# Forgetting-attention and S5 transformer block step with Winograd-style feed-forward

A Trainium2 kernel in Tile, and a series of changes to it. Each change is traced through the code, then its result is given.

The kernel runs one block over 1,056 token columns: normalisation, an S5 mixer and attention, the output projection, a gate loop, and a feed-forward part with squared ReLU. In most of the projections and in the feed-forward part, each fp32 matmul operand is split, usually by ScalarE and VectorE or GpSimd, into a high and a low fp32r half, and three matmuls per product rebuild the precision in PSUM. The feed-forward replaces eight quadrant products by seven: the gate loop prepares the operand combinations `tb` from `ub`, sixteen up iterations write `gd`, and seven down groups accumulate into `pacc`, with an eighth group done directly through `ws`. SBUF pools open and close on a left and a right stack, PSUM pools are swapped by `psum`, and `accd`, `ed` and `gd` pass data through DRAM. The build derives the waits for data from the recorded reads and writes of each tile, and a slot goes to a tile at its first write, once an earlier holder has been released behind all its accessors.

## The inputs

The reference program's inputs, by name, type and shape:

~~~text
x_prompt: float32 [1, 1024, 1024]
x_sample: float32 [8, 4, 1024]
cache_k: float32 [1, 40, 128, 8, 64]
cache_v: float32 [1, 40, 128, 8, 64]
cache_logf: float32 [1, 40, 128, 8]
state_re: float32 [1, 8, 32, 64]
state_im: float32 [1, 8, 32, 64]
page_table: int32 [8, 4]
p_prompt: float32 [1, 1, 1024, 256]
p_sample: float32 [1, 8, 4, 256]
ln_in_g: float32 [1024]
ln_in_b: float32 [1024]
w_in: float32 [1, 1024, 2056]
b_f: float32 [1, 8]
lam_re: float32 [1, 32, 64]
lam_im: float32 [1, 32, 64]
log_dt: float32 [1, 32]
b_re: float32 [1, 32, 64, 16]
b_im: float32 [1, 32, 64, 16]
c_re: float32 [1, 32, 16, 64]
c_im: float32 [1, 32, 16, 64]
d_skip: float32 [1, 32, 16]
w_glu: float32 [1, 512, 512]
b_glu: float32 [1, 512]
w_out: float32 [1, 1024, 1024]
ln1_g: float32 [1, 1024]
ln1_b: float32 [1, 1024]
w_up: float32 [1, 1024, 4096]
w_down: float32 [1, 4096, 1024]
w_pe: float32 [1, 256, 1024]
w_pg: float32 [1, 1024, 1024]
b_pg: float32 [1, 1024]
ln2_g: float32 [1, 1024]
ln2_b: float32 [1, 1024]
~~~

## The kernel

This version passes the check below. Parts that the changes do not touch are left out, as marked.

~~~python
from contextlib import ExitStack
import numpy as np
import concourse.bass as bass
import concourse.tile as tile
from concourse import mybir
F32 = mybir.dt.float32
F32R = mybir.dt.float32r
I32 = mybir.dt.int32
U32 = mybir.dt.uint32
AF = mybir.ActivationFunctionType
ALU = mybir.AluOpType
AX = mybir.AxisListType
PSUM = bass.MemoryType.PSUM
DRAM = bass.MemoryType.DRAM
D = 1024
T = 1024
NS = 32
NT = T + NS
KD = D // 128
CH = NT // 3
HN = NT // 2
PC = NT // 4
H = 8
HD = 64
AW = 512
L = 8
NC = T // L
CB = NC + 8
NG = 32
GH = 16
FF = 4096
ALPHA = float(2.0 ** 0.25)
EPS = 1e-5
NEG = -1e30
TWO_PI = 6.283185307179586
MAGIC = 12582912.0
# ... lines 37 to 60 left out
def fox_s5_step(tc, a, o):
    nc = tc.nc
    V, S, G, PE, SY = nc.vector, nc.scalar, nc.gpsimd, nc.tensor, nc.sync
    ctx = ExitStack()
    def pool(name, bufs=1, stack=ctx, side="left", space=None):
        if space is DRAM:
            return stack.enter_context(tc.tile_pool(name=name, bufs=bufs, space=space))
        kw = {} if space is None else {"space": space}
        return stack.enter_context(tc.tile_pool(name=name, bufs=bufs, side=side, reuse_waits="tile", **kw))
    def tt(e, out, x, y, op):
        e.tensor_tensor(out, x, y, op=op)
    def ts(e, out, x, s1, op0, s2=None, op1=None):
        if op1 is None:
            e.tensor_scalar(out, x, s1, None, op0=op0)
        else:
            e.tensor_scalar(out, x, s1, s2, op0=op0, op1=op1)
    def stt(out, x, s, y, op0, op1):
        V.scalar_tensor_tensor(out=out, in0=x, scalar=s, in1=y, op0=op0, op1=op1)
    def f(x):
        return x.bitcast(F32)
    MUL, ADD, SUB, MAX, MIN = ALU.mult, ALU.add, ALU.subtract, ALU.max, ALU.min
# ... lines 82 to 84 left out
    cur = {}
    def psum(name, **bufs):
        if cur:
            cur["ctx"].close()
        cur["ctx"] = ExitStack()
        cur["pool"] = pool(name, stack=cur["ctx"], space=PSUM)
        cur["bufs"] = bufs
    def bank2(name, tag="w"):
        return cur["pool"].tile([128, 2, 512], F32, tag=tag, name=name, bufs=cur["bufs"][tag])
    def bank(name="x", tag="b"):
        return cur["pool"].tile([128, 512], F32, tag=tag, name=name, bufs=cur["bufs"][tag])
    psum("psA", w=2, b=2, f=2)
    cst = cp.tile([128, OM], F32, name="cst")
    ident = cst[:, IDENT:IDENT + 128]
    hd = dp.tile([NT, D], F32, name="hd")
    qd = dp.tile([2, AW, NT], F32, name="qd")
    kkd = dp.tile([2, AW, NT], F32, name="kkd")
    vd = dp.tile([NT, AW], F32, name="vd")
    mixd = dp.tile([D, NT], F32, name="mixd")
    ud = dp.tile([4, 128, L * CB], F32, name="ud")
    yd = dp.tile([4, 128, L * CB], F32, name="yd")
    kd = dp.tile([NG, GH, 128], F32, name="kd")
    rld = dp.tile([H, T], F32, name="rld")
    mxd = dp.tile([H, 2, 8, 128], F32, name="mxd")
    cad = dp.tile([H, 10, T], F32, name="cad")
    pfd = dp.tile([8, H, 512], F32, name="pfd")
    lfd = dp.tile([8, H, 4], F32, name="lfd")
    w_in = a["w_in"][0]
    tiles = [(i * 128, 128) for i in range(8)] + [(T, NS)]
    mh = cp.tile([128, 1], F32, name="mh")
    V.memset(mh, -0.5)
    def tok_rows(prompt, sample, t0, r):
        return prompt[t0:t0 + r] if t0 < T else sample
    x_p, x_s = a["x_prompt"][0], a["x_sample"].rearrange("b t d -> (b t) d")
    def col128(vec, n, name, p=cp):
        t = p.tile([128, n], F32, name=name)
        SY.dma_start(out=t, in_=vec.rearrange("(k p) -> p k", p=128))
        return t
    def bcast(vec, name, p):
        t = p.tile([128, D], F32, name=name)
        SY.dma_start(out=t, in_=vec.rearrange("(o d) -> o d", o=1).broadcast_to([128, D]))
        return t
    def load_w(ap, nk=8, hi_eng=None):
        raw = wp.tile([128, nk, 128], F32, tag="raw", name="raw", bufs=2)
        SY.dma_start(out=raw, in_=ap.rearrange("(k p) c -> p k c", p=128))
        hi = wp.tile([128, nk, 128], F32R, tag="whi", name="whi", bufs=2)
        lo = wp.tile([128, nk, 128], F32R, tag="wlo", name="wlo", bufs=2)
        S.copy(hi, raw)
        tt(V, lo, raw, f(hi), SUB)
        return hi, lo
    def mm3(outs, w, x, nk):
        whi, wlo = w
        xhi, xlo = x
        for out, c0, n in outs:
            for k in range(nk):
                for i, (wt, xt) in enumerate(((whi, xhi), (whi, xlo), (wlo, xhi))):
                    PE.matmul(out, lhsT=wt[:, k], rhs=xt[:, k, c0:c0 + n],
                              start=(k == 0 and i == 0), stop=(k == nk - 1 and i == 2))
    def dense(w, x, nk, n=CH, last=CH):
        p2, p1 = bank2("mm2"), bank("mm1")
        mm3([(p2[:, 0, :n], 0, n), (p2[:, 1, :n], n, n), (p1[:, :last], 2 * n, last)], w, x, nk)
        return p2[:, :, :n], p1[:, :last]
    def ln_norm(p, halves, r):
        st = p.tile([128, 2, 6], F32, tag="lnst", name="st", bufs=3)
        for j, x in enumerate(halves):
            V.bn_stats(out=st[:r, j, :], in_=x)
        mv = p.tile([128, 2], F32, tag="lnmv", name="mv", bufs=3)
        V.bn_aggr(out=mv[:r], in_=st[:r])
        rs = p.tile([128, 1], F32, tag="lnrs", name="rs", bufs=3)
        ts(V, rs[:r], mv[:r, 1:2], EPS, ADD)
        tt(G, rs[:r], rs[:r], mh[:r], ALU.pow)
        nb = p.tile([128, 1], F32, tag="lnnb", name="nb", bufs=3)
        stt(nb[:r], mv[:r, 0:1], -1.0, rs[:r], MUL, MUL)
        return nb, rs
    hctx = ExitStack()
    hp = pool("hT", stack=hctx)
    hhi = hp.tile([128, KD, NT], F32R, name="hhi")
    hlo = hp.tile([128, KD, NT], F32R, name="hlo")
    with ExitStack() as st0:
        lp = pool("ln0", stack=st0, side="right")
        def load_x(i):
            t0, r = tiles[i]
            xt = lp.tile([128, D], F32, tag="x", name="xt", bufs=3)
            SY.dma_start(out=xt[:r], in_=tok_rows(x_p, x_s, t0, r))
            return xt
# ... lines 170 to 173 left out
        wvh = lp.tile([128, KD, AW], F32R, name="wvh")
        wvl = lp.tile([128, KD, AW], F32R, name="wvl")
        for k in range(0, KD, 2):
            raw = wp.tile([128, 2, AW], F32, tag="raw", name="rawv", bufs=2)
# ... lines 178 to 182 left out
        for i, (t0, r) in enumerate(tiles):
            xt = xts[i] if i < 3 else load_x(i)
            nb, rs = ln_norm(lp, [xt[:r, :512], xt[:r, 512:]], r)
            ht = lp.tile([128, D], F32, tag="h", name="ht", bufs=2)
# ... lines 187 to 200 left out
            vs = lp.tile([128, AW], F32, tag="v", name="vs", bufs=2)
# ... lines 202 to 213 left out
    with ExitStack() as st1:
        sc = pool("ssmc", stack=st1)
        sp = pool("ssm", 1, stack=st1, side="right")
        NP2 = 2 * HD
        def bc(x, shape, *axes):
            for ax in axes:
                x = x.unsqueeze(ax)
            return x.broadcast_to(shape)
        def small(name):
            return sc.tile([128, NG], F32, name=name)
        def flip(name="xps"):
            return bank(name, "f")
        lamt = sc.tile([64, 2, 64], F32, name="lamt")
# ... lines 227 to 231 left out
        lam = sc.tile([128, 2, NG], F32, name="lam")
# ... lines 233 to 236 left out
        def exp_acc(x, name):
            n, r, q = small(name + "n"), small(name + "r"), small(name + "q")
            ni = sc.tile([128, NG], I32, name=name + "i")
# ... lines 240 to 258 left out
        def wrap(x, name):
            n, r = small(name + "n"), small(name + "r")
            ts(V, n, x, 1.0 / TWO_PI, MUL, MAGIC, ADD)
            ts(V, n, n, MAGIC, SUB)
            stt(r, n, -C1, x, MUL, ADD)
            stt(r, n, -C2, r, MUL, ADD)
            stt(r, n, -C3, r, MUL, ADD)
            ts(V, r, r, 3.1415925, MIN, -3.1415925, MAX)
            return r
        hpi = sc.tile([128, 1], F32, name="hpi")
# ... lines 269 to 279 left out
        pr = sc.tile([128, 9, NG], F32, name="pr")
        pi = sc.tile([128, 9, NG], F32, name="pi")
# ... lines 282 to 285 left out
        ta = sc.tile([128, 4, NG], F32, name="ta")
# ... lines 287 to 311 left out
        bbr, bbi = (sc.tile(sh, F32, name=n) for n in ("bbr", "bbi"))
        bri = ep.tile([128, 2, NG, GH], F32, tag="e", name="bri")
        bre, bim = bri[:, 0], bri[:, 1]
        tc1 = ep.tile(sh, F32, tag="kt", name="tc1", bufs=1)
# ... lines 316 to 324 left out
        p1, p2 = (sc.tile([128, 9, NG], F32, name=n) for n in ("p1", "p2"))
        q1, q2 = (sc.tile([128, L, NG], F32, name=n) for n in ("q1", "q2"))
# ... lines 327 to 336 left out
        crr, cii = (sc.tile([128, NG, GH], F32, name=n) for n in ("crr", "cii"))
        for dst, nm in ((crr, "c_re"), (cii, "c_im")):
            ct = ep.tile([128, 4, 2, HD], F32, tag="e", name="ct")
# ... lines 340 to 345 left out
        h0 = sc.tile([128, 8, NG], F32, name="h0")
        h0w = sc.tile([128, 8, NG], F32, name="h0w")
        for dst, order in ((h0, ("state_re", "state_im")), (h0w, ("state_im", "state_re"))):
            t = ep.tile([128, 2, 2, HD], F32, tag="e", name="h0t")
# ... lines 350 to 355 left out
        fs = sc.tile([128, 8, NG], F32, name="fs")
        a4 = sc.tile([128, 2, NG], F32, name="a4")
# ... lines 358 to 364 left out
        hlast = sc.tile([128, NG], F32, name="hlast")
# ... lines 366 to 372 left out
        fr, fh, fl_ = (sc.tile([128, 16], F32, name=n) for n in ("fr", "fh_", "fl_"))
        fhr = sc.tile([128, 16], F32R, name="fhr")
        m8p = sc.tile([128, 16], F32, name="m8p")
# ... lines 376 to 384 left out
        def tables(m):
            tcos = sp.tile(sh, F32, tag="tcos", name="tcos")
            tsin = sp.tile(sh, F32, tag="tsin", name="tsin")
            q = slice(4 * m, 4 * m + 4)
            t1, t2 = (sp.tile(sh, F32, tag=n, name=n) for n in ("ra", "rb"))
            tt(V, t1, bc(fh[:, q], sh, 2), bc(iota, sh, 1), MUL)
            tt(V, t2, bc(fl_[:, q], sh, 2), bc(iota, sh, 1), MUL)
            n = sp.tile(sh, F32, tag="rc", name="rn")
# ... lines 393 to 402 left out
        dsk = sc.tile([128, 8], F32, name="dsk")
# ... lines 404 to 407 left out
        def operators(m):
            gs = slice(8 * m, 8 * m + 8)
            def outer(x, y, n):
                xb = x[:, gs].unsqueeze(2).broadcast_to([128, 8, n, GH])
                yb = y[:, :, gs].rearrange("p j g -> p g j").unsqueeze(3).broadcast_to([128, 8, n, GH])
                return xb, yb
            pt_ = sp.tile([128, 8, 9, GH], F32, tag="pts", name="pts", bufs=2)
            tmp = sp.tile([128, 8, 9, GH], F32, tag="cat", name="cat", bufs=1)
# ... lines 416 to 419 left out
            ab = sp.tile([128, 8, L, GH], F32, tag="ab", name="ab", bufs=1)
            abt = sp.tile([128, 8, L, GH], F32, tag="cat", name="abt", bufs=1)
# ... lines 422 to 424 left out
            q_ = sp.tile([128, 8, 128], F32, tag="qt", name="qt", bufs=2)
# ... lines 426 to 431 left out
            bs = sp.tile([128, 8, 32], F32, tag="bs", name="bs")
# ... lines 433 to 442 left out
            ks = sp.tile([128, 2, 128], F32, tag="ks", name="ks", bufs=1)
# ... lines 444 to 449 left out
            tp = sp.tile([128, 8, 128], F32, tag="toep", name="toep", bufs=2)
# ... lines 451 to 455 left out
        def chunks(w):
            for c in range(3):
                ps = bank("mmc", ptag[0])[:, :CH]
                mm3([(ps, c * CH, CH)], w, (hhi, hlo), KD)
                yield c, ps
        u_t = {}
        def project_u(m):
            w = load_w(w_in[:, 3 * AW + H + 128 * m:3 * AW + H + 128 * (m + 1)])
            us = sp.tile([128, L, CB], F32, tag="us", name="us", bufs=1)
# ... lines 465 to 473 left out
            ut = sp.tile([128, 8, CB], F32, tag="ut", name="ut", bufs=2)
# ... lines 475 to 478 left out
        def mixer(m):
            ut, q_, pt_, tp = u_t.pop(m), qt.pop(m), pts.pop(m), toep.pop(m)
            q4 = slice(4 * m, 4 * m + 4)
            xs = sp.tile([128, 4, 2, CB], F32, tag="xs", name="xs")
# ... lines 483 to 494 left out
            xa, xb, ra, rb = (sp.tile(sh, F32, tag=n, name=n) for n in ("xa", "xb", "ra", "rb"))
# ... lines 496 to 501 left out
            rm = sp.tile(sh, F32, tag="rc", name="rm")
# ... lines 503 to 509 left out
            hs = sp.tile([128, 4, 2, NC + 1], F32, tag="hs", name="hs")
            G.memset(hs[:, :, :, 0:1], 0.0)
            ha, hb = (sp.tile(sh, F32, tag=n, name=n) for n in ("ra", "rb"))
            ra, rb = (sp.tile(sh, F32, tag=n, name=n) for n in ("rc", "rd"))
# ... lines 514 to 525 left out
            yg = sp.tile([128, 8, CB], F32, tag="us", name="yg")
# ... lines 527 to 546 left out
        if True:
            rawf = sp.tile([128, KD, H], F32, tag="ra", name="rawf")
            SY.dma_start(out=rawf, in_=w_in[:, 3 * AW:3 * AW + H].rearrange("(k p) c -> p k c", p=128))
            wf = sp.tile([128, KD, 40], F32R, tag="xs", name="wf")
# ... lines 551 to 553 left out
            bf = sc.tile([8, 1], F32, name="bf")
            SY.dma_start(out=bf, in_=a["b_f"].rearrange("o h -> h o"))
            fx = ep.tile([8, 3, CH], F32, tag="e", name="fx")
# ... lines 557 to 568 left out
            A, B, C, Dd = (sp.tile([128, 72], F32, tag=t, name=n) for n, t in
# ... lines 570 to 585 left out
            lf = ep.tile([8, NT], F32, tag="e", name="lf")
# ... lines 587 to 597 left out
            one = sp.tile([8, T], F32, tag="qt", name="one", bufs=2)
            G.memset(one, 1.0)
            c_ = ep.tile([8, T], F32, tag="e", name="csum")
            V.tensor_tensor_scan(out=c_, data0=one, data1=lf[:, 0:T], initial=0.0, op0=MUL, op1=ADD)
            cx = ep.tile([128, T], F32R, tag="e", name="cx")
# ... lines 603 to 609 left out
        ks_t = cp.tile([128, 4, NS], F32, name="kst")
        qs_t = cp.tile([128, 4, NS], F32, name="qst")
        def project_k(m):
            w = load_w(w_in[:, AW + 128 * m:AW + 128 * (m + 1)])
            ke = ep.tile([128, NT], F32, tag="e", name="ke")
            for c, ps in chunks(w):
                cs_ = slice(c * CH, (c + 1) * CH)
                kh = ep.tile([128, CH], F32R, tag="eh", name="kh")
                kl = ep.tile([128, CH], F32R, tag="el", name="kl")
# ... lines 619 to 625 left out
            for u in range(3):
                kt = ep.tile([128, 4, 128], F32, tag="kt", name="kt", bufs=1)
# ... lines 628 to 638 left out
        def project_q(m):
            w = load_w(w_in[:, 128 * m:128 * (m + 1)])
            for c, ps in chunks(w):
                cs_ = slice(c * CH, (c + 1) * CH)
                qh = ep.tile([128, CH], F32R, tag="eh", name="qh")
                ql = ep.tile([128, CH], F32R, tag="el", name="ql")
                S.mul(qh, ps, -0.125)
                stt(ql, ps, -0.125, f(qh), MUL, SUB)
                SY.dma_start(out=qd[0, 128 * m:128 * m + 128, cs_], in_=f(qh))
                SY.dma_start(out=qd[1, 128 * m:128 * m + 128, cs_], in_=f(ql))
            tt(G, qs_t[:, m], f(qh[:, CH - NS:CH]), f(ql[:, CH - NS:CH]), ADD)
# ... lines 650 to 660 left out
        so = sc.tile([128, 3, 128], F32, name="so")
# ... lines 662 to 676 left out
    msk = ap_.tile([128, 512], F32, name="msk", bufs=1)
    G.memset(msk[:, 0:384], 0.0)
    G.tensor_copy(msk[:, 384:512], cst[:, TRI:TRI + 128])
    lsum = ap_.tile([128, H, 12], F32, name="lsum", bufs=1)
    def maxima(h):
        hs_ = slice(h * 64, h * 64 + 64)
        qa = aq_.tile([128, T], F32R, tag="qa", name="qa", bufs=3)
        qb = aq_.tile([128, T], F32R, tag="qb", name="qb", bufs=3)
        ka = aq_.tile([128, T], F32R, tag="ka", name="ka", bufs=3)
        kb = aq_.tile([128, T], F32R, tag="kb", name="kb", bufs=3)
# ... lines 687 to 694 left out
        nm = ap_.tile([128, 8], F32, tag="nm", name="nm")
        for i in range(8):
            W = 128 * (i + 1)
# ... lines 698 to 700 left out
            if nb == 2:
                nm1 = ap_.tile([128, 1], F32, tag="nm1", name="nm1")
# ... lines 703 to 719 left out
        mx = ap_.tile([8, 2, 128], F32R, tag="mx", name="mx")
# ... lines 721 to 725 left out
    def values(h):
        hs_ = slice(h * 64, h * 64 + 64)
        qa, qb, ka, kb = at.pop(h)
        vr = aq_.tile([128, 8, HD], F32, tag="vr", name="vr")
        SY.dma_start(out=vr, in_=vd[0:T].rearrange("(i p) c -> p i c", p=128)[:, :, hs_])
        vv = aq_.tile([128, 8, 2, HD], F32R, tag="vv", name="vv")
# ... lines 732 to 734 left out
        for j in range(8):
            q0 = 128 * j
            ps_ = {}
            for u, (lo, hi) in enumerate(((q0, 512), (max(q0, 512), T))):
# ... lines 739 to 746 left out
                pe = ap_.tile([128, 512], F32, tag="pe", name="pe", bufs=4)[:, 0:n]
                S.activation(out=pe, in_=ps, func=AF.Exp, scale=-1.0)
                ph = ap_.tile([128, 512], F32R, tag="ph", name="ph", bufs=4)[:, 0:n]
                V.tensor_copy(ph, pe)
                pl = ap_.tile([128, 512], F32R, tag="pl", name="pl", bufs=4)[:, 0:n]
                tt(G, pl, pe, f(ph), SUB)
                ps_[u] = (ph, pl)
            for u, (lo, hi) in enumerate(((q0, 512), (max(q0, 512), T))):
# ... lines 755 to 761 left out
                if j == last:
                    ol = ap_.tile([64, 512], F32, tag="ol", name="ol", bufs=1)
                    S.copy(ol, po[u][64:128])
                    oh = ap_.tile([64, 512], F32, tag="oh", name="oh")
# ... lines 766 to 770 left out
    def steps(n):
        for _ in range(n):
            next(ahead, None)
# ... lines 774 to 780 left out
    rl = ap_.tile([128, H, 8], F32, name="rl", bufs=1)
# ... lines 782 to 785 left out
    rlt = ap_.tile([64, 128], F32, name="rlt", bufs=1)
# ... lines 787 to 789 left out
    with ExitStack() as st1:
        bp = pool("smp", 2, stack=st1)
        om_c = bp.tile([128, 512], F32, name="om_c", bufs=1)
        SY.dma_start(out=om_c, in_=a["consts"][:, OM:END])
        pt32 = a["page_table"].rearrange("b p -> (b p)").bitcast(I32).rearrange("(n w) -> n w", w=2)[:, 0:1]
        idx = bp.tile([32, 1], I32, name="idx", bufs=1)
        SY.dma_start(out=idx, in_=pt32)
        idr = bp.tile([1, 32], I32, name="idr", bufs=1)
        SY.dma_start(out=idr, in_=pt32.rearrange("n w -> w n"))
        pf = bp.tile([32, 128, H], F32, name="pf", bufs=1)
# ... lines 800 to 802 left out
        pfh = bp.tile([32, H, 128], F32, name="pfh", bufs=1)
# ... lines 804 to 806 left out
        c_ = bp.tile([64, 516], F32, name="c_", bufs=1)
        SY.dma_start(out=c_[:, 0:512], in_=pfd.rearrange("b h t -> (b h) t"))
        SY.dma_start(out=c_[:, 512:516], in_=lfd.rearrange("b h t -> (b h) t"))
        on = bp.tile([64, 516], F32, name="on", bufs=1)
        G.memset(on, 1.0)
        cc = bp.tile([64, 516], F32, name="cc", bufs=1)
        V.tensor_tensor_scan(out=cc, data0=on, data1=c_, initial=0.0, op0=MUL, op1=ADD)
        nc_ = bp.tile([64, 516], F32, name="nc_", bufs=1)
        ts(V, nc_, cc, -1.0, MUL)
        qbd = bp.tile([128, 8, 4, 32], F32, name="qbd", bufs=1)
# ... lines 817 to 820 left out
        vsm = bp.tile([NS, AW], F32, name="vsm", bufs=1)
        SY.dma_start(out=vsm, in_=vd[T:NT])
        oT = bp.tile([128, 4, NS], F32, name="oT", bufs=1)
        for half in range(2):
            sel = cst[0:64, SEL + half * 128:SEL + half * 128 + 128]
            kTs = []
            for b4 in range(4):
                b = half * 4 + b4
                kT = bp.tile([128, 4, 4, 128], F32, tag="kT", name="kT", bufs=4)
                for g in range(4):
                    kp = bp.tile([128, AW], F32, tag="kp", name="kp", bufs=3)
# ... lines 832 to 859 left out
            cq = bp.tile([128, 4], F32, tag="cq", name="cq")
            tt(V, cq, pn[:, 4:8], cst[:, QM:QM + 4], MUL)
            cq1 = bp.tile([128, 1], F32, tag="cq1", name="cq1")
            V.tensor_reduce(out=cq1, in_=cq, axis=AX.X, op=ADD)
            p = bp.tile([128, 516], F32, tag="p", name="p")
            ts(V, p[:, 0:512], ps, cq1, ADD)
            stt(p[:, 512:516], pn[:, 0:4], cq1, cst[:, NM:NM + 4], ADD, ADD)
            nm = bp.tile([128, 1], F32, tag="nm", name="nm")
            V.tensor_reduce(out=nm, in_=p, axis=AX.X, op=MAX, negate=True)
            ll = bp.tile([128, 1], F32, tag="ll", name="ll")
# ... lines 870 to 872 left out
            pT = bp.tile([128, 4, 128], F32, tag="pT", name="pT", bufs=1)
# ... lines 874 to 877 left out
            pe = bp.tile([128, 8, 4], F32, tag="pe", name="pe")
# ... lines 879 to 882 left out
            pnT = bp.tile([32, 128], F32, tag="pnT", name="pnT")
            S.copy(pnT, t[0:32, 0:128])
            po = bank("po", "f")
            for g in range(5):
                for b4 in range(4):
# ... lines 888 to 892 left out
                    vp = bp.tile([128, AW], F32, tag="vp", name="vp", bufs=4)
# ... lines 894 to 899 left out
            om = bp.tile([128, AW], F32, tag="om", name="om", bufs=1)
# ... lines 901 to 907 left out
    with ExitStack() as st1:
        gp = pool("glu", stack=st1)
        NB = L * CB
        yh = gp.tile([128, 4, NB], F32R, name="yh")
        yl = gp.tile([128, 4, NB], F32R, name="yl")
        for m in range(4):
            yf = gp.tile([128, NB], F32, tag="yf", name="yf", bufs=2)
# ... lines 915 to 917 left out
        for m in range(4):
            w = load_w(a["w_glu"][0][:, 128 * m:128 * m + 128], nk=4)
            sg = gp.tile([128, NB], F32, tag="sg", name="sg", bufs=2)
# ... lines 921 to 925 left out
            yf = gp.tile([128, NB], F32, tag="yf", name="yf2", bufs=2)
            SY.dma_start(out=yf, in_=yd[m])
            mo = gp.tile([128, NT], F32, tag="mo", name="mo")
# ... lines 929 to 934 left out
    ed = dp.tile([D, NT], F32, name="ed")
    with ExitStack() as st2:
        pp = pool("ple", stack=st2, side="right")
        peh = pp.tile([128, 2, NT], F32R, name="peh")
        pel = pp.tile([128, 2, NT], F32R, name="pel")
        for i, (t0, r) in enumerate(tiles):
            pt_ = pp.tile([128, 256], F32, tag="p", name="pt", bufs=3)
# ... lines 942 to 948 left out
        for m in range(8):
            w = load_w(a["w_pe"][0][:, 128 * m:128 * m + 128], nk=2)
            em = pp.tile([128, NT], F32, tag="em", name="em", bufs=2)
            for c in range(3):
                ps = bank("mmpe", "s")[:, :CH]
                mm3([(ps, c * CH, CH)], w, (peh, pel), 2)
                S.copy(em[:, c * CH:(c + 1) * CH], ps)
            SY.dma_start(out=ed[128 * m:128 * m + 128], in_=em)
    mixv = mixd.rearrange("(k p) t -> p k t", p=128)
    dv = "p (c n) -> p c n"
    psum("psC", w=2, b=4)
    h1ctx = ExitStack()
    h1p = pool("h1", stack=h1ctx, side="right")
    h1bctx = ExitStack()
    h1b = pool("h1b", stack=h1bctx)
    ub = {}
    for kh, th in ((0, 0), (1, 0), (1, 1), (0, 1)):
        p = h1b if (kh, th) == (0, 1) else h1p
        ub[kh, th] = [p.tile([128, 4, HN], F32R, name=f"u{n}{kh}{th}") for n in "hl"]
    with ExitStack() as st1:
        wop = pool("wo", stack=st1, side="right")
        op = pool("out", 2, stack=st1)
        woh = wop.tile([128, KD, D], F32R, name="woh")
        wol = wop.tile([128, KD, D], F32R, name="wol")
        for k in range(KD):
            raw = op.tile([128, D], F32, tag="rawo", name="rawo")
            SY.dma_start(out=raw, in_=a["w_out"][0][k * 128:(k + 1) * 128])
            S.copy(woh[:, k], raw)
            tt(V, wol[:, k], raw, f(woh[:, k]), SUB)
        pend = []
        def finish():
            z, t0, r = pend.pop(0)
            u_ = op.tile([128, KD, 128], F32, tag="u", name="u", bufs=1)
            for c in range(2):
# ... lines 983 to 985 left out
                for k in range(4):
                    j = 4 * c + k
                    S.activation(out=u_[:, j, :r], in_=pt_[:, k, :r], func=AF.Identity,
                                 scale=g1[:, j:j + 1], bias=b1[:, j:j + 1])
            for kh in range(2):
                for th, lo, hi in ((0, t0, min(t0 + r, HN)), (1, max(t0, HN), t0 + r)):
                    if lo < hi:
# ... lines 993 to 996 left out
        for i, (t0, r) in enumerate(tiles):
            ht = op.tile([128, D], F32, tag="ht", name="ht")
            SY.dma_start(out=ht[:r], in_=hd[t0:t0 + r])
            pss = [bank("pso") for c in range(2)]
            for k0 in (0, 4):
                mx = op.tile([128, 4, 128], F32, tag="mx", name="mx")
                SY.dma_start(out=mx[:, :, :r], in_=mixv[:, k0:k0 + 4, t0:t0 + r])
                if k0 == 0 and t0 < T:
                    rb = op.tile([128, 4, 128], F32, tag="rb", name="rb")
# ... lines 1006 to 1009 left out
                mh_ = op.tile([128, 4, 128], F32R, tag="mxh", name="mxh")
                ml_ = op.tile([128, 4, 128], F32R, tag="mxl", name="mxl")
                S.copy(mh_[:, :, :r], mx[:, :, :r])
                tt(V, ml_[:, :, :r], mx[:, :, :r], f(mh_[:, :, :r]), SUB)
                for c, ps in enumerate(pss):
                    cs_ = slice(c * 512, (c + 1) * 512)
                    for k in range(4):
                        for j, (x, w) in enumerate(((mh_, woh), (mh_, wol), (ml_, woh))):
                            PE.matmul(ps[:r], lhsT=x[:, k, :r], rhs=w[:, k0 + k, cs_],
                                      start=(k0 + k + j == 0), stop=(k0 + k == KD - 1 and j == 2))
            z = op.tile([128, D], F32, tag="z", name="z", bufs=3)
            for c, ps in enumerate(pss):
                cs_ = slice(c * 512, (c + 1) * 512)
                stt(z[:r, cs_], ht[:r, cs_], ALPHA, ps[:r], MUL, ADD)
            nb, rs = ln_norm(op, [z[:r, :512], z[:r, 512:]], r)
            S.activation(out=z[:r], in_=z[:r], func=AF.Identity, scale=rs[:r], bias=nb[:r])
            pend.append((z, t0, r))
            if len(pend) > 1:
                finish()
        while pend:
            finish()
    accd = [dp.tile([128, NT], F32, name=f"accd{i}") for i in range(KD)]
    gd = [dp.tile([256, NT], F32, name=f"gd{i}") for i in range(FF // 256)]
    psum("psG", w=4)
    tctx = ExitStack()
    tp_ = pool("comb", stack=tctx, side="right")
    tb = {j: [tp_.tile([128, 4, HN], F32R, name=f"t{n}{j}") for n in "hl"] for j in (3, 1, 0, 2)}
    def split(x, hi, lo, e=V):
        S.copy(hi, x)
        tt(e, lo, x, f(hi), SUB)
    with ExitStack() as st1:
        pp = pool("gate", stack=st1)
        for m in range(8):
            w = load_w(a["w_pg"][0][:, 128 * m:128 * m + 128])
            if m < 4:
                x, y = [pp.tile([128, 2, HN], F32, tag=f"x{j}", name="x") for j in range(2)]
            sg = pp.tile([128, NT], F32, tag="sg", name="sgp", bufs=2)
            for th in range(2):
                ps = bank2("mmg")
                for c in range(2):
                    for k in range(KD):
                        xh, xl = (x[:, k % 4, c * PC:(c + 1) * PC] for x in ub[k // 4, th])
                        for n, (wt, xt) in enumerate(((w[0], xh), (w[0], xl), (w[1], xh))):
                            PE.matmul(ps[:, c, :PC], lhsT=wt[:, k], rhs=xt, start=(k == 0 and n == 0),
                                      stop=(k == KD - 1 and n == 2))
                S.activation(out=sg[:, th * HN:(th + 1) * HN].rearrange(dv, c=2), in_=ps[:, :, :PC], func=AF.Sigmoid,
                             bias=bpg[:, m:m + 1])
            em = pp.tile([128, NT], F32, tag="em", name="emr", bufs=2)
            SY.dma_start(out=em, in_=ed[128 * m:128 * m + 128])
            tt(V, em, em, sg, MUL)
            h1 = pp.tile([128, 2, HN], F32, tag="h1", name="h1t", bufs=2)
            for th in range(2):
                uh, ul = ub[m // 4, th]
                tt(G, h1[:, th], f(uh[:, m % 4]), f(ul[:, m % 4]), ADD)
            stt(em, h1.rearrange("p a n -> p (a n)"), ALPHA, em, MUL, ADD)
            SY.dma_start(out=accd[m], in_=em)
            if m < 4:
                k = m
                for th in range(2):
                    for kh, z in enumerate((x, y)):
                        uh, ul = ub[kh, th]
                        tt(G, z[:, th], f(uh[:, k]), f(ul[:, k]), ADD)
                x11, x12, x21, x22 = x[:, 0], x[:, 1], y[:, 0], y[:, 1]
                tt(G, x11, x12, x11, SUB)
                tt(G, x12, x22, x12, SUB)
                tt(G, x22, x22, x11, SUB)
                tt(G, x21, x21, x22, SUB)
                for t, (hi, lo) in zip((x11, x22, x12, x21), (tb[j] for j in range(4))):
                    split(t, hi[:, k], lo[:, k])
    h1bctx.close()
    def sums(p, x11, x12, x21, x22, n):
        s1, s2, s3, s4 = (p.tile([128, n, 128], F32, tag=f"s{j}", name="s") for j in range(4))
        tt(G, s1, x21, x22, ADD)
        tt(G, s2, s1, x11, SUB)
        tt(G, s3, x11, x21, SUB)
        tt(G, s4, x12, s2, SUB)
        return s1, s2, s3, s4
    def ring(p, x, n, bufs, e=V):
        x_ = p.tile([128, 2, n, 128], F32R, tag="a", name="a", bufs=bufs)
        split(x, x_[:, 0], x_[:, 1], e)
        return x_[:, 0], x_[:, 1]
    def wraw():
        return (wp.tile([128, 8, 128], d, tag=t, name=t, bufs=2)
                for t, d in (("raw", F32), ("whi", F32R), ("wlo", F32R)))
    def product(ps, w, x, n, start):
        for k in range(n):
            for j, (wt, xt) in enumerate(((w[0], x[0]), (w[0], x[1]), (w[1], x[0]))):
                for p in range(2):
                    PE.matmul(ps[p][:, :PC], lhsT=wt[:, k], rhs=xt[:, k, p * PC:(p + 1) * PC],
                              start=(start and k == 0 and j == 0), stop=(k == n - 1 and j == 2), skip_group_check=True)
    psum("psU", a=2, b=4, c=2)
    xs_ = (ub[0, 0], tb[1], ub[1, 0], tb[0], tb[2], ub[1, 1], tb[3])
    NP_ = FF // 256
    with ExitStack() as st1:
        up_ = pool("up", stack=st1)
        for i in range(NP_):
            r0, hi, lo = wraw()
            ca, cb = (up_.tile([128, NT], F32, tag=n, name=n) for n in ("ca", "cb"))
            tl = lambda n: [up_.tile([128, PC], F32, tag=f"{n}{p}", name=n) for p in range(2)]
            p1, p5, u2, v = (tl(n) for n in ("p1", "p5", "u2", "v"))
            r1 = up_.tile([128, KD, 128], F32, tag="raw", name="raw1", bufs=2)
            for z, raw in ((i, r0), (i + NP_, r1)):
                SY.dma_start(out=raw, in_=a["w_up"][0][:, z * 128:z * 128 + 128].rearrange("(k p) c -> p k c", p=128))
            split(r0, hi, lo)
            s1, s2, s3, s4 = sums(up_, r0[:, 0:4], r0[:, 4:8], r1[:, 0:4], r1[:, 4:8], 4)
            s2, s1, s3, s4, x22 = (ring(up_, x, 4, 7) for x in (s2, s1, s3, s4, r1[:, 4:8]))
            ws = [(hi[:, 0:4], lo[:, 0:4]), s2, (hi[:, 4:8], lo[:, 4:8]), s1, s3, s4, x22]
            pa, pb, pc = ([bank(n, n[1]) for p in range(2)] for n in ("pa", "pb", "pc"))
            at = lambda x, h, p: x[:, h * HN + p * PC:h * HN + (p + 1) * PC]
            def evac(n):
                for p in range(2):
                    if n == 0:
                        S.copy(p1[p], pa[p][:, :PC])
                    elif n == 1:
                        tt(V, u2[p], pb[p][:, :PC], p1[p], ADD)
                    elif n == 2:
                        S.copy(at(ca, 0, p), pa[p][:, :PC])
                    elif n == 3:
                        S.copy(p5[p], pc[p][:, :PC])
                    elif n == 4:
                        tt(V, v[p], pb[p][:, :PC], p1[p], ADD)
                        tt(G, at(cb, 1, p), v[p], p5[p], ADD)
                    elif n == 5:
                        tt(V, at(ca, 1, p), pc[p][:, :PC], u2[p], ADD)
                    else:
                        tt(V, at(cb, 0, p), pb[p][:, :PC], p1[p], ADD)
            for n in ((0, 2, 1, 3, 4, 5, 6) if i == 0 else (0, 1, 3, 2, 4, 5, 6)):
                product((pa, pb, pa, pc, pb, pc, pb)[n], ws[n], xs_[n], 4, n in (0, 1, 3))
                evac(n)
            for z, c in ((i, ca), (i + NP_, cb)):
                stt(c, c, 0.0, c, MAX, MUL)
                SY.dma_start(out=gd[z // 2][z % 2 * 128:z % 2 * 128 + 128], in_=c)
    tctx.close()
    h1ctx.close()
    psum("psD", b=8)
    NG_ = NP_ // 2
    dctx = ExitStack()
    dw = pool("downw", stack=dctx)
    pap = pool("pacc", stack=dctx)
    dn = pool("down", stack=dctx, side="right")
    P1, P6, P7, P5, P2, P3, P4, P8 = range(8)
    pacc = {m: (dn if m == 3 else pap).tile([128, 8, HN], F32, name=f"pacc{m}") for m in (3, 0, 1, 2)}
    acc = [pacc[m % 4][:, P2 + m // 4 * 2:P4 + m // 4 * 2].rearrange("p a n -> p (a n)") for m in range(KD)]
    gn = [0]
    def gslot(shape):
        n = gn[0] % 3
        gn[0] += 1
        return dn.tile(shape, F32, tag=f"g{n}", name="g")
    def put(x, e=V):
        xx = dn.tile([128, 2, 2, HN], F32R, tag="x", name="x", bufs=8)
        split(x, xx[:, 0], xx[:, 1], e)
        return xx[:, 0], xx[:, 1]
    def gload(gr):
        res = []
        for z in (gr, gr + NG_):
            g = gslot([128, 2, NT])
            SY.dma_start(out=g, in_=gd[z].rearrange("(k p) t -> p k t", p=128))
            res += [g[:, :, 0:HN], g[:, :, HN:NT]]
        return res
    def q(x, fh, dh):
        return x.rearrange("p (f k h) c -> p f k h c", f=2, k=2)[:, fh, :, dh]
    def dload(gr, m):
        raw, hi, lo = wraw()
        for j, z in enumerate((2 * gr, 2 * gr + NP_)):
            for dh in range(2):
                d0 = (4 * dh + m) * 128
                SY.dma_start(out=q(raw, j, dh),
                             in_=a["w_down"][0][z * 128:z * 128 + 256, d0:d0 + 128].rearrange("(k p) c -> p k c", p=128))
        return raw, hi, lo
    for gr in range(NG_ - 1):
        x11, x12, x21, x22 = gload(gr)
        xs_ = {P1: put(x11), P2: put(x21), P3: put(x22)}
        tt(G, x11, x12, x11, SUB)
        xs_[P5] = put(x11)
        tt(G, x12, x22, x12, SUB)
        xs_[P7] = put(x12, V)
        tt(G, x22, x22, x11, SUB)
        xs_[P6] = put(x22)
        tt(G, x21, x21, x22, SUB)
        xs_[P4] = put(x21, V)
        for m in range(4):
            raw, hi, lo = dload(gr, m)
            if gr == 0:
                for u in range(2):
                    SY.dma_start(out=pacc[m][:, P2 + 2 * u:P4 + 2 * u],
                                 in_=accd[m + 4 * u].rearrange("p (a n) -> p a n", a=2))
            split(raw, hi, lo)
            ss = sums(dw, q(raw, 0, 0), q(raw, 1, 0), q(raw, 0, 1), q(raw, 1, 1), 2)
            s1, s2, s3, s4 = (ring(dw, x, 2, 8, G) for x in ss)
            x11, x12, x22 = ((q(hi, fh, dh), q(lo, fh, dh)) for fh, dh in ((0, 0), (1, 0), (1, 1)))
            for j, w in ((P1, x11), (P2, x12), (P3, s4), (P5, s1), (P7, s3), (P6, s2), (P4, x22)):
                ps = [bank("pd") for p in range(2)]
                product(ps, w, xs_[j], 2, True)
                for p in range(2):
                    o = pacc[m][:, j, p * PC:(p + 1) * PC]
                    if gr == 0 and j < P2:
                        S.copy(o, ps[p][:, :PC])
                    else:
                        tt(V, o, ps[p][:, :PC], o, ADD)
            if gr == NG_ - 2:
                x = pacc[m]
                for n, (o, z) in enumerate(((P6, P1), (P2, P1), (P3, P5), (P7, P6), (P3, P6), (P4, P7), (P8, P5), (P8, P7))):
                    tt((V, G, G, V, V, V, G, G)[n], x[:, o], x[:, o], x[:, z], ADD)
    x11, x12, x21, x22 = gload(NG_ - 1)
    xs_ = [(put(x11), put(x21)), (put(x12), put(x22))]
    ws = []
    for m in range(4):
        raw, hi, lo = dload(NG_ - 1, m)
        if m < 2:
            split(raw, hi, lo)
            ws.append([[(q(hi, fh, dh), q(lo, fh, dh)) for fh in range(2)] for dh in range(2)])
        else:
            ws.append([[ring(dw, q(raw, fh, dh), 2, 8) for fh in range(2)] for dh in range(2)])
    psum("psL", w=2, b=4)
    with ExitStack() as st1:
        lp = pool("ln2", 2, stack=st1)
        gb = gslot([128, 2, NT])
        for j, x in enumerate((a["ln2_g"][0], a["ln2_b"][0])):
            SY.dma_start(out=gb[:, j, 0:D], in_=x.rearrange("(o d) -> o d", o=1).broadcast_to([128, D]))
        g_b, b_b = gb[:, 0, 0:D], gb[:, 1, 0:D]
        done = 0
        for c0 in range(0, NT, PC):
            th = c0 // HN
            for m in range(KD):
                ps = bank("mml")[:, :PC]
                for fh in range(2):
                    w, x = ws[m % 4][m // 4][fh], xs_[th][fh]
                    for k in range(2):
                        for j, (wt, xt) in enumerate(((w[0], x[0]), (w[0], x[1]), (w[1], x[0]))):
                            PE.matmul(ps, lhsT=wt[:, k], rhs=xt[:, k, c0 - th * HN:c0 - th * HN + PC],
                                      start=(fh + k + j == 0), stop=(fh + k == 2 and j == 2))
                o = acc[m][:, c0:c0 + PC]
                tt(V, o, ps, o, ADD)
            for t0, r in tiles[done:]:
                if t0 + r > c0 + PC:
                    break
                done += 1
# ... lines 1247 to 1259 left out
_INS = ["x_prompt", "x_sample", "cache_k", "cache_v", "cache_logf", "state_re", "state_im", "page_table",
# ... lines 1261 to 1263 left out
_OUTS = [("o_yp", (T, D), (1, T, D)), ("o_ys", (NS, D), (8, 4, D)),
# ... lines 1265 to 1268 left out
def kernel(**inputs):
# ... lines 1270 to 1273 left out
    for name in _INS + ["consts"]:
# ... lines 1275 to 1278 left out
        a[name] = nc.dram_tensor(f"in_{name}_dram", x.shape, mybir.dt.from_np(x.dtype), kind="ExternalInput").ap()
    for name, shape, _ in _OUTS:
        a[name] = nc.dram_tensor(f"out_{name}_dram", shape, F32, kind="ExternalOutput").ap()
# ... lines 1282 to 1286 left out
~~~

## The check

Each version is built for the chip and then run in the instruction-level simulator with its race detector on. The run must end, and the outputs must be finite and agree with the reference within bounds. A version can fail by a data race (a PSUM bank conflict among them), a semaphore race, a deadlock, NaN or inf, wrong values, a read of memory that it has not written, or a refusal by the build. The simulator fills memory that was never written with NaN and refuses most reads of bytes that still belong to an earlier tile. Tile gives a tile its slot at its first write; tiles of one tag take their slots in the order in which the code first writes them, while other ready work may be reordered; a deadlock over slots is found when the kernel is built.

## Change 1, to the kernel above

~~~diff
--- before.py
+++ after.py
@@ -1062,7 +1062,7 @@
                 uh, ul = ub[m // 4, th]
                 tt(G, h1[:, th], f(uh[:, m % 4]), f(ul[:, m % 4]), ADD)
             stt(em, h1.rearrange("p a n -> p (a n)"), ALPHA, em, MUL, ADD)
-            SY.dma_start(out=accd[m], in_=em)
+            G.dma_start(out=accd[m], in_=em)
             if m < 4:
                 k = m
                 for th in range(2):
~~~

The store of `em` into `accd[m]` in the gate loop is issued from the GpSimd queue instead of the sync queue. Two things are to be checked: whether each of the two `em` slots stays unwritten until the store that reads it has completed, and whether every load of `accd` into `pacc` waits for the store now issued from GpSimd.

The tag `em` has `bufs=2` in `pp`, so the load `SY.dma_start(out=em, in_=ed[128 * m:128 * m + 128])` of `m` + 2 refills the slot that `m` used. Four instructions touch the tile of one `m`: that load, `tt(V, em, em, sg, MUL)`, the `stt` and the store. The slot is released behind all four, so the refill waits for the store's full count. The Trainium skill's DMA page says that for a GpSimd-issued transfer all 16 engines post an increment after their data, so 16 also means that `em` has been read. The store itself waits for `stt`, whose `h1` comes from GpSimd additions that stand before it, so GpSimd's queue closes no circle.

`accd` holds eight tiles, each written whole once, for `m` 0 to 7. The loads `in_=accd[m + 4 * u]` run at `gr == 0` with `m` 0 to 3 and `u` 0 to 1, which names each tile once. Each `accd` entry is a tracked tile, so its load on the sync queue waits for the store's completion, whichever queue issued it. The transfer is a plain fp32 copy, which GpSimd can issue.

Verdict: it passes the check.

Result: the version passed the check.

## Change 2, to the kernel above

~~~diff
--- before.py
+++ after.py
@@ -1033,7 +1033,7 @@
     psum("psG", w=4)
     tctx = ExitStack()
     tp_ = pool("comb", stack=tctx, side="right")
-    tb = {j: [tp_.tile([128, 4, HN], F32R, name=f"t{n}{j}") for n in "hl"] for j in (3, 1, 0, 2)}
+    tb = [[tp_.tile([128, 4, HN], F32R, name=f"t{n}{j}") for n in "hl"] for j in range(4)]
     def split(x, hi, lo, e=V):
         S.copy(hi, x)
         tt(e, lo, x, f(hi), SUB)
~~~

`tb` becomes a list whose tile pairs are created in the order 0 to 3, instead of a dict filled in the order 3, 1, 0, 2. Two things are to be checked: whether each `tb[j]` used by `split` and `xs_` still names the same operand, and whether later tiles placed over the `comb` pool's bytes wait for the last reads of the `tb` tiles there.

Every pair is created with `name=f"t{n}{j}"`, and list index `j` returns the pair that carries that number. `(tb[j] for j in range(4))` matches `x11, x22, x12, x21` with pairs 0 to 3, and `split` fills blocks `k` 0 to 3 of each. `xs_` then hands `tb[1]`, `tb[0]`, `tb[2]` and `tb[3]` to products 1, 3, 4 and 6. All eight tiles have 8,448 bytes per partition, 67,584 together in any order, so every name still means the same operand.

The last reads are the matmuls of those four products at `i` = 15, after which `tctx.close()` and `h1ctx.close()` give back 67,584 and 50,688 bytes on the right. The right-hand pool `down` needs 16,896 for `pacc3`, 25,344 for the three `g` tags and 67,584 for `x`, so it reaches over both areas. Its pool has `reuse_waits="tile"`: a first write waits for the released tile whose bytes it covers, and that release stands behind all the tile's matmuls. Creation order can move which pair lies below, and the wait moves with it. No up product needs a `down` tile, so no circle arises.

Verdict: it passes the check.

Result: the version passed the check.

## Change 3, on top of change 2

~~~diff
--- before.py
+++ after.py
@@ -962,7 +962,7 @@
     h1bctx = ExitStack()
     h1b = pool("h1b", stack=h1bctx)
     ub = {}
-    for kh, th in ((0, 0), (1, 0), (1, 1), (0, 1)):
+    for kh, th in ((1, 1), (0, 0), (1, 0), (0, 1)):
         p = h1b if (kh, th) == (0, 1) else h1p
         ub[kh, th] = [p.tile([128, 4, HN], F32R, name=f"u{n}{kh}{th}") for n in "hl"]
     with ExitStack() as st1:
@@ -1041,8 +1041,6 @@
         pp = pool("gate", stack=st1)
         for m in range(8):
             w = load_w(a["w_pg"][0][:, 128 * m:128 * m + 128])
-            if m < 4:
-                x, y = [pp.tile([128, 2, HN], F32, tag=f"x{j}", name="x") for j in range(2)]
             sg = pp.tile([128, NT], F32, tag="sg", name="sgp", bufs=2)
             for th in range(2):
                 ps = bank2("mmg")
@@ -1065,6 +1063,7 @@
             SY.dma_start(out=accd[m], in_=em)
             if m < 4:
                 k = m
+                x, y = [pp.tile([128, 2, HN], F32, tag=f"x{j}", name="x") for j in range(2)]
                 for th in range(2):
                     for kh, z in enumerate((x, y)):
                         uh, ul = ub[kh, th]
@@ -1074,7 +1073,7 @@
                 tt(G, x12, x22, x12, SUB)
                 tt(G, x22, x22, x11, SUB)
                 tt(G, x21, x21, x22, SUB)
-                for t, (hi, lo) in zip((x11, x22, x12, x21), (tb[j] for j in range(4))):
+                for t, (hi, lo) in zip((x11, x22, x12, x21), tb):
                     split(t, hi[:, k], lo[:, k])
     h1bctx.close()
     def sums(p, x11, x12, x21, x22, n):
@@ -1104,9 +1103,6 @@
         up_ = pool("up", stack=st1)
         for i in range(NP_):
             r0, hi, lo = wraw()
-            ca, cb = (up_.tile([128, NT], F32, tag=n, name=n) for n in ("ca", "cb"))
-            tl = lambda n: [up_.tile([128, PC], F32, tag=f"{n}{p}", name=n) for p in range(2)]
-            p1, p5, u2, v = (tl(n) for n in ("p1", "p5", "u2", "v"))
             r1 = up_.tile([128, KD, 128], F32, tag="raw", name="raw1", bufs=2)
             for z, raw in ((i, r0), (i + NP_, r1)):
                 SY.dma_start(out=raw, in_=a["w_up"][0][:, z * 128:z * 128 + 128].rearrange("(k p) c -> p k c", p=128))
@@ -1115,6 +1111,9 @@
             s2, s1, s3, s4, x22 = (ring(up_, x, 4, 7) for x in (s2, s1, s3, s4, r1[:, 4:8]))
             ws = [(hi[:, 0:4], lo[:, 0:4]), s2, (hi[:, 4:8], lo[:, 4:8]), s1, s3, s4, x22]
             pa, pb, pc = ([bank(n, n[1]) for p in range(2)] for n in ("pa", "pb", "pc"))
+            ca, cb = (up_.tile([128, NT], F32, tag=n, name=n) for n in ("ca", "cb"))
+            tl = lambda n: [up_.tile([128, PC], F32, tag=f"{n}{p}", name=n) for p in range(2)]
+            p1, p5, u2, v = (tl(n) for n in ("p1", "p5", "u2", "v"))
             at = lambda x, h, p: x[:, h * HN + p * PC:h * HN + (p + 1) * PC]
             def evac(n):
                 for p in range(2):
@@ -1133,7 +1132,7 @@
                         tt(V, at(ca, 1, p), pc[p][:, :PC], u2[p], ADD)
                     else:
                         tt(V, at(cb, 0, p), pb[p][:, :PC], p1[p], ADD)
-            for n in ((0, 2, 1, 3, 4, 5, 6) if i == 0 else (0, 1, 3, 2, 4, 5, 6)):
+            for n in ((0, 2, 1, 3, 4, 5, 6) if i == 0 else (0, 1, 2, 3, 4, 5, 6)):
                 product((pa, pb, pa, pc, pb, pc, pb)[n], ws[n], xs_[n], 4, n in (0, 1, 3))
                 evac(n)
             for z, c in ((i, ca), (i + NP_, cb)):
@@ -1182,11 +1181,11 @@
         tt(G, x11, x12, x11, SUB)
         xs_[P5] = put(x11)
         tt(G, x12, x22, x12, SUB)
-        xs_[P7] = put(x12, V)
+        xs_[P7] = put(x12, G)
         tt(G, x22, x22, x11, SUB)
         xs_[P6] = put(x22)
         tt(G, x21, x21, x22, SUB)
-        xs_[P4] = put(x21, V)
+        xs_[P4] = put(x21, G)
         for m in range(4):
             raw, hi, lo = dload(gr, m)
             if gr == 0:
~~~

The change reorders the `ub` allocations and the up-projection products, moves several `tile()` calls later, and computes the P7 and P4 low halves on GpSimd. Two things are to be checked: whether `pa` is copied to `p1` before product 2 accumulates onto it, and whether tiles placed over the `ub` and `tb` bytes wait for the last reads there.

Product 0 opens both `pa` banks with `start`, and `S.copy(p1[p], pa[p][:, :PC])` reads them in `evac(0)`. In the order `(0, 1, 2, 3, 4, 5, 6)` the next writer of `pa` is product 2, and its first matmul on a bank waits for the copy that reads that bank. Product 0 set the written bits of all 264 columns; by the Trainium skill's PSUM page, a matmul without the first flag adds there. `pb` and `pc` lie in other banks, 2 + 4 + 2 making eight.

`ub` keeps its keys. Products 0, 2 and 5 read three of its pairs and products 1, 3, 4 and 6 read `tb`; those pools close after sixteen iterations. `ub[0, 1]` is last read in the gate loop, before `h1bctx.close()`. With `reuse_waits="tile"`, a first write over any of these bytes waits for all accessors of the tile below.

The moved `tile()` calls claim no slot until the additions into `x` and `y` or `evac` write. In `put(x12, G)` and `put(x21, G)`, GpSimd's subtraction follows GpSimd's own write and `S.copy`.

Verdict: it passes the check.

Result: the version passed the check.

## Change 4, on top of change 3

~~~diff
--- before.py
+++ after.py
@@ -1181,11 +1181,11 @@
         tt(G, x11, x12, x11, SUB)
         xs_[P5] = put(x11)
         tt(G, x12, x22, x12, SUB)
-        xs_[P7] = put(x12, G)
+        xs_[P7] = put(x12, V)
         tt(G, x22, x22, x11, SUB)
         xs_[P6] = put(x22)
         tt(G, x21, x21, x22, SUB)
-        xs_[P4] = put(x21, G)
+        xs_[P4] = put(x21, V)
         for m in range(4):
             raw, hi, lo = dload(gr, m)
             if gr == 0:
@@ -1194,7 +1194,7 @@
                                  in_=accd[m + 4 * u].rearrange("p (a n) -> p a n", a=2))
             split(raw, hi, lo)
             ss = sums(dw, q(raw, 0, 0), q(raw, 1, 0), q(raw, 0, 1), q(raw, 1, 1), 2)
-            s1, s2, s3, s4 = (ring(dw, x, 2, 8, G) for x in ss)
+            s1, s2, s3, s4 = (ring(dw, x, 2, 6, V) for x in ss)
             x11, x12, x22 = ((q(hi, fh, dh), q(lo, fh, dh)) for fh, dh in ((0, 0), (1, 0), (1, 1)))
             for j, w in ((P1, x11), (P2, x12), (P3, s4), (P5, s1), (P7, s3), (P6, s2), (P4, x22)):
                 ps = [bank("pd") for p in range(2)]
@@ -1218,7 +1218,7 @@
             split(raw, hi, lo)
             ws.append([[(q(hi, fh, dh), q(lo, fh, dh)) for fh in range(2)] for dh in range(2)])
         else:
-            ws.append([[ring(dw, q(raw, fh, dh), 2, 8) for fh in range(2)] for dh in range(2)])
+            ws.append([[ring(dw, q(raw, fh, dh), 2, 6) for fh in range(2)] for dh in range(2)])
     psum("psL", w=2, b=4)
     with ExitStack() as st1:
         lp = pool("ln2", 2, stack=st1)
~~~

The P7 and P4 low halves and the down-projection `ring` low halves move to VectorE, and the `ring` slot count in `dw` goes from 8 to 6. Two things are to be checked: whether each group's `product` calls release `a` slots in the order `ring` requests them, and whether six slots hold all `a` tiles that `ws` keeps live together.

Each `m` of a group requests `s1, s2, s3, s4`, and the products read `s4` at P3, `s1` at P5, `s3` at P7 and `s2` at P6. With six slots the next `m` can write two tiles; its third takes the slot freed after P3 and its fourth the one freed after P5. The products that free them read only tiles already holding slots, so the loop advances.

After the loop, `m` 2 and `m` 3 each call `ring(dw, q(raw, fh, dh), 2, 6)` four times, and `ws` keeps all eight tiles. Six get slots: four of `m` 2 and the `dh` 0 pair of `m` 3. The seventh, `ws[3][1][0]`, needs a slot for `S.copy(hi, x)`. Each of the six is read in all four `c0` passes, so none is released before the pass at 792. Yet in pass 0 at `m` = 7, the first matmul into the bank reads `ws[3][1][0]`. Banks of tag `b` are first written in code order, so no bank of pass 264 can begin earlier. The copy waits for pass 792, and pass 792 waits for the copy.

Verdict: it deadlocks.

Result: the version deadlocked.

~~~text
DeadlockException: Deadlock detected!
Tile a_16756 (needed by I-16757, InstTensorCopy from kernel.py::1038) is waiting for a slot of tag 'a' (without tag= or offset=, a tile's tag is its name) of pool 'downw' (bufs=6); all of that tag's slots are held by a_16731, a_16734, a_16737, a_16740, a_16750, a_16753.
If the tiles on a line above must be live at the same time, raise bufs= for their tag or give some of them another tag.
  line 1281, in kernel: with tile.TileContext(nc, schedule_with_timeline_sim=True) as tc:
~~~

## Change 5, on top of change 3

~~~diff
--- before.py
+++ after.py
@@ -1181,11 +1181,11 @@
         tt(G, x11, x12, x11, SUB)
         xs_[P5] = put(x11)
         tt(G, x12, x22, x12, SUB)
-        xs_[P7] = put(x12, G)
+        xs_[P7] = put(x12, V)
         tt(G, x22, x22, x11, SUB)
         xs_[P6] = put(x22)
         tt(G, x21, x21, x22, SUB)
-        xs_[P4] = put(x21, G)
+        xs_[P4] = put(x21, V)
         for m in range(4):
             raw, hi, lo = dload(gr, m)
             if gr == 0:
~~~

The low halves of the P7 and P4 operands are computed on VectorE instead of GpSimd. Two things are to be checked: whether VectorE reads `x12` and `x21` after GpSimd's subtractions into them and before a later `gload` refills their slots, and whether both halves of each `x` tile are written before `product` reads them and kept until its last matmul.

`tt(G, x12, x22, x12, SUB)` and `tt(G, x21, x21, x22, SUB)` write the two operands, and each `put` follows its subtraction in the code, so VectorE's read waits for GpSimd's write. `x12` and `x21` are views of `g` tiles, whose tags `g0`, `g1`, `g2` have one slot each. A tag returns three `gslot` calls later, and that load is a first write that waits for every accessor of the old tile, VectorE's subtraction included. Both inputs of the subtraction start at partition 0, so the Trainium skill's VectorE hang, which needs an instruction with two SBUF inputs in different quadrants, cannot start from it.

An `x` tile gets its high half from `S.copy` and its low half from VectorE, and `product` reads `x[0]` and `x[1]`, so its matmuls wait for both engines. One operand is read by 12 matmuls for each of four `m`. Eight slots serve seven tiles per group, requested as P1, P2, P3, P5, P7, P6, P4. The products at `m` 3 finish them in that same order, so the next group's first `put` uses the spare slot and each later one takes a slot whose matmuls have ended.

Verdict: it passes the check.

Result: the version passed the check.
